# A change to a kernel

A Trainium2 kernel in Tile. Each change is traced through the code before it is run; then its result is given, and at the end why.

## The inputs

From the reference program:

~~~python
D_MODEL = 1024
BATCH = 1
SEQ = 512
DEPTH = 2
CTX_LEN = 256
GRID_W = 64
A_WIDTH = 512
A_GROUPS = 4
CHUNK = 128
B_HEADS = 8
B_QK_DIM = 64
B_V_DIM = 2 * B_QK_DIM
B_WIDTH = B_HEADS * B_V_DIM
QK_COLS = 2 * B_HEADS * B_QK_DIM
Q_BLOCK = 128
ROPE_THETA = 10000.0
C_WIDTH = 512
CONV_W = 3
N_BRANCH = 3
D_FF = 2816
EPS = 1e-6
A_U = 0
A_V = A_U + A_WIDTH
B_Q = A_V + A_WIDTH
B_K = B_Q + QK_COLS
B_V = B_K + QK_COLS
C_IN = B_V + B_WIDTH
GATE = C_IN + 3 * C_WIDTH
IN_COLS = GATE + N_BRANCH * D_MODEL
kernel_name = 'hybrid_sgu_diffattn_shortconv_dit'
_drawn_inputs = setup_inputs
def setup_inputs(seed: int = 0) -> dict:
    key = jax.random.key(seed)
    ks = jax.random.split(key, 32)
    D = D_MODEL
    def nrm(k, shape, scale):
        return jax.random.normal(k, shape, jnp.float32) * scale
    return {
        'x': nrm(ks[0], (BATCH, SEQ, D), 1.0),
        'c': nrm(ks[1], (BATCH, D), 1.0),
        'ctx': nrm(ks[2], (BATCH, CTX_LEN, D), 1.0),
        'c_ctx': nrm(ks[3], (D,), 1.0),
        'ada_w': nrm(ks[4], (DEPTH, D, 6 * D), 0.5 * D ** -0.5),
        'ada_b': nrm(ks[5], (DEPTH, 6 * D), 0.02),
        'norm1_g': 1.0 + nrm(ks[6], (DEPTH, D), 0.02),
        'norm2_g': 1.0 + nrm(ks[7], (DEPTH, D), 0.02),
        'w_in': nrm(ks[8], (DEPTH, D, IN_COLS), D ** -0.5),
        'sgu_ln_g': 1.0 + nrm(ks[9], (DEPTH, A_WIDTH), 0.02),
        'sgu_w': nrm(ks[10], (DEPTH, A_GROUPS, CHUNK, CHUNK), CHUNK ** -0.5),
        'sgu_b': 1.0 + nrm(ks[11], (DEPTH, A_GROUPS, CHUNK), 0.02),
        'q_norm_g': 1.0 + nrm(ks[12], (DEPTH, B_QK_DIM), 0.02),
        'k_norm_g': 1.0 + nrm(ks[13], (DEPTH, B_QK_DIM), 0.02),
        'lam_q1': nrm(ks[14], (DEPTH, B_QK_DIM), 0.1),
        'lam_k1': nrm(ks[15], (DEPTH, B_QK_DIM), 0.1),
        'lam_q2': nrm(ks[16], (DEPTH, B_QK_DIM), 0.1),
        'lam_k2': nrm(ks[17], (DEPTH, B_QK_DIM), 0.1),
        'subln_g': 1.0 + nrm(ks[18], (DEPTH, B_V_DIM), 0.02),
        'conv_w': nrm(ks[19], (DEPTH, CONV_W, C_WIDTH), CONV_W ** -0.5),
        'w_br_a': nrm(ks[20], (DEPTH, A_WIDTH, D), A_WIDTH ** -0.5),
        'w_br_b': nrm(ks[21], (DEPTH, B_WIDTH, D), B_WIDTH ** -0.5),
        'w_br_c': nrm(ks[22], (DEPTH, C_WIDTH, D), C_WIDTH ** -0.5),
        'w_out': nrm(ks[23], (DEPTH, D, D), D ** -0.5),
        'ffn_up': nrm(ks[24], (DEPTH, D, 2 * D_FF), D ** -0.5),
        'ffn_conv_w': nrm(ks[25], (DEPTH, CONV_W, 2 * D_FF), CONV_W ** -0.5),
        'ffn_conv_b': nrm(ks[26], (DEPTH, 2 * D_FF), 0.02),
        'ffn_down': nrm(ks[27], (DEPTH, D_FF, D), D_FF ** -0.5),
    }
def setup_inputs(seed=0):
    import zlib
    import numpy as np
    out = dict(_drawn_inputs(seed))
    spreads = {}
    factors = {'norm1_g': 4.613,
     'norm2_g': 17.838,
     'sgu_ln_g': 50.845,
     'sgu_b': 50.054,
     'q_norm_g': 32.15,
     'k_norm_g': 27.687,
     'lam_q1': 3.558,
     'lam_k1': 11.266,
     'lam_q2': 3.613,
     'lam_k2': 4.852,
     'subln_g': 200.0,
     'ffn_conv_b': 21.031}
    for name, (base, spread) in spreads.items():
        noise = np.random.default_rng([zlib.crc32(name.encode()), seed]).standard_normal(out[name].shape)
        drawn = base * np.exp(spread * noise) if base else spread * noise
        out[name] = __import__('jax').numpy.asarray(drawn.astype(out[name].dtype))
    for name, factor in factors.items():
        out[name] = (out[name] * factor).astype(out[name].dtype)
    return out
~~~

## The kernel

This version passes the check below. Parts that the changes do not touch are left out, as marked.

~~~python
import math
from contextlib import ExitStack
from itertools import islice
import numpy as np
import concourse.bass as bass
import concourse.tile as tile
from concourse import mybir
from concourse.masks import make_identity
F32 = mybir.dt.float32
F32R = mybir.dt.float32r
I32 = mybir.dt.int32
AF = mybir.ActivationFunctionType
ALU = mybir.AluOpType
AX = mybir.AxisListType
PSUM = bass.MemoryType.PSUM
DRAM = bass.MemoryType.DRAM
NL, NC, T, D = 512, 256, 768, 1024
NH, QD, VD = 8, 64, 128
FF = 2816
NFT = FF // 128
EPS = 1e-6
GROUPS = [(0, 8), (8, 16), (16, 22)]
C_U, C_VS, C_Q, C_K, C_V, C_C, C_G = 0, 512, 1024, 2048, 3072, 4096, 5632
PC_ADAB, PC_N1, PC_N2, PC_CW, PC_FW, PC_FB, PC_SUB, PC_LNG = 0, 48, 56, 64, 76, 208, 252, 253
PC_N = 257
RW_QG, RW_KG, RW_QS, RW_KS, RW_LAM, RW_N = 0, 64, 128, 192, 256, 512
N_HALF = 2 * (NH * 3 + 12 + 4 + 4 + 24 + 8 + 8 + 8 + 44 + 24)
N_ADA = 8 * 24
N_LAST = 3
def weave(*gens):
    act = [[g, 0.0, float(tot)] for g, tot in gens]
    while act:
        act.sort(key=lambda e: e[1] / e[2])
        e = act[0]
        try:
            e[1] += next(e[0])
        except StopIteration:
            act.remove(e)
class Stream:
    def __init__(self, nc, dram, pool, rbufs, sbufs):
        self.nc, self.dram, self.pool = nc, dram, pool
        self.rbufs, self.sbufs = rbufs, sbufs
        self.lo_eng = nc.vector
        self.keys, self.loaded, self.split = [], 0, 0
        self.raw, self.hl = {}, {}
    def load_to(self, n):
        n = min(n, N_HALF)
        while self.loaded < n:
            i = self.loaded
            t = self.pool.tile([128, 1024], F32, tag="wraw", bufs=self.rbufs, name="wraw")
            self.nc.sync.dma_start(t, self.dram[i])
            self.raw[i] = t
            self.loaded += 1
    def split_to(self, n):
        n = min(n, N_HALF)
        while self.split < n:
            i = self.split
            self.load_to(i + 1)
            raw = self.raw.pop(i)
            hi = self.pool.tile([128, 1024], F32R, tag="whi", bufs=self.sbufs, name="whi")
            lo = self.pool.tile([128, 1024], F32R, tag="wlo", bufs=self.sbufs, name="wlo")
            self.nc.scalar.copy(hi, raw)
            self.lo_eng.tensor_tensor(lo, raw, hi.bitcast(F32), ALU.subtract)
            self.hl[i] = (hi, lo)
            self.split += 1
    def take(self, *key, ahead=1):
        i = len(self.keys)
        self.keys.append(key)
        self.split_to(i + 1 + ahead)
        self.load_to(i + 1 + ahead + self.rbufs)
        return self.hl.pop(i)
    def ahead(self):
        i = len(self.keys) + 2
        self.split_to(i)
        self.load_to(i + self.rbufs)
class Raw:
    def __init__(self, nc, dram, pool, bufs):
        self.nc, self.dram, self.pool, self.bufs, self.limit = nc, dram, pool, bufs, 0
        self.keys, self.loaded, self.raw = [], 0, {}
    def load_to(self, n):
        while self.loaded < min(n, self.limit):
            i = self.loaded
            t = self.pool.tile([128, 512], F32, tag="araw", bufs=self.bufs, name="araw")
            self.eng.dma_start(t, self.dram[i])
            self.raw[i] = t
            self.loaded += 1
    def start(self, pool, chunks, bufs, eng):
        self.eng = eng
        self.pool, self.bufs = pool, bufs
        self.limit = len(self.keys) + 8 * chunks
        self.load_to(len(self.keys) + min(bufs, 2))
    def take(self, *key):
        i = len(self.keys)
        self.keys.append(key)
        self.load_to(i + 1)
        return self.raw.pop(i)
class Net:
    def __init__(self, tc, d, out):
        self.tc, self.nc, self.d, self.out = tc, tc.nc, d, out
        self.later, self.pre = [], {}
        self.np = 0
    def rsqrt(self, pool, v, n, tag):
        y = pool.tile([128, n], F32, tag=tag + "y", bufs=1, name="rsy")
        t = pool.tile([128, n], F32, tag=tag + "t", bufs=1, name="rst")
        nv = pool.tile([128, n], F32, tag=tag + "n", bufs=1, name="rsn")
        self.rsqrt_in(y, v, t, nv)
        return y
    def rsqrt_in(self, y, v, t, nv):
        nc = self.nc
        nc.vector.tensor_scalar(y.bitcast(I32), v.bitcast(I32), 1, None, ALU.logical_shift_right)
        nc.vector.tensor_scalar(y.bitcast(I32), y.bitcast(I32), -1, 0x5F3759DF, ALU.mult, ALU.add)
        nc.vector.tensor_scalar(nv, v, -0.5, None, ALU.mult)
        for _ in range(3):
            nc.vector.tensor_tensor(t, y, y, ALU.mult)
            nc.vector.tensor_tensor(t, t, nv, ALU.mult)
            nc.vector.scalar_tensor_tensor(y, t, 1.5, y, ALU.add, ALU.mult)
    def split(self, hi, lo, x):
        self.nc.scalar.copy(hi, x)
        self.nc.vector.tensor_tensor(lo, x, hi.bitcast(F32), ALU.subtract)
    def gemm(self, w, ks, xs, segs, pss, c0=0, first=True, last=True):
        nc = self.nc
        hi, lo = w
        n = len(ks)
        for i, k in enumerate(ks):
            hh = hi[:, (c0 + k) * 128:(c0 + k + 1) * 128]
# ... lines 126 to 133 left out
    def fm(self, key, ks=None, xs=None, segs=None, w=None, c0=0, ahead=True):
        if key in self.pre:
            self.flush()
            return self.pre.pop(key)
        segs = segs or self.segs
        w = w or self.ws.take(*key)
        pss = [self.mm.tile([128, 512], F32, tag="mm", name="mm") for _ in segs]
        self.gemm(w, ks or list(range(8)), xs or self.h, segs, pss, c0)
        if ahead:
            self.ws.ahead()
            self.flush()
        return pss
    def flush(self):
        todo, self.later = self.later, []
        for f in todo:
            f()
    def ada_fin(self, cols, l, n):
        for s, c in enumerate(cols):
            self.nc.vector.tensor_tensor(self.mod[l][s][:, 4 * n:4 * n + 4], c,
                                         self.pc[l][:, PC_ADAB + 4 * n:PC_ADAB + 4 * n + 4], ALU.add)
    def ada_pe(self, l, n):
        nc = self.nc
        ps = self.ad.tile([128, 512], F32, tag="ad", name="ad")
        for q in range(8):
            raw = self.ast.take(l, n, q)
            nc.tensor.matmul(ps[0:2, :], lhsT=self.silu[:, q, :], rhs=raw, start=(q == 0), stop=(q == 7))
            self.ast.load_to(len(self.ast.keys) + self.ast.bufs)
            if q < 7:
                yield 1000
        rows = self.small.tile([2, 512], F32, tag="adarow", bufs=1, name="adarow")
        nc.scalar.copy(rows, ps[0:2, :])
        yield 1000
        def fin():
            pt = self.ad.tile([128, 512], F32, tag="ad", name="ad")
            for i in range(4):
                nc.tensor.transpose(pt[:, 2 * i:2 * i + 2], rows[:, i * 128:(i + 1) * 128], self.ident[0:2, 0:2])
            pv = pt[:, 0:8].rearrange("p (i s) -> p s i", s=2)
            self.ada_fin([pv[:, s, :] for s in range(2)], l, n)
        yield fin
    def ada_dve(self, l, n):
        nc = self.nc
        ns = 2 if l == 0 or n < 4 else 1
        acc = [self.ast.pool.tile([128, 512], F32, tag=f"aacc{s}", bufs=2, name="aacc") for s in range(ns)]
        for q in range(8):
            raw = self.ast.take(l, n, q)
            for s in range(ns):
                sc = self.silu[:, q, s:s + 1]
                if q == 0:
                    nc.vector.tensor_scalar(acc[s], raw, sc, None, ALU.mult)
                else:
                    nc.vector.scalar_tensor_tensor(acc[s], raw, sc, acc[s], ALU.mult, ALU.add)
            self.ast.load_to(len(self.ast.keys) + self.ast.bufs)
            yield 500 * ns
        def fin():
            pt = self.ad.tile([128, 512], F32, tag="ad", name="ad")
            for s in range(ns):
                for i in range(4):
                    nc.tensor.matmul(pt[:, 4 * s + i:4 * s + i + 1], lhsT=acc[s][:, i * 128:(i + 1) * 128],
                                     rhs=self.ones[:, 0:1], start=True, stop=True)
            self.ada_fin([pt[:, 4 * s:4 * s + 4] for s in range(ns)], l, n)
        yield fin
    def ada_chunks(self, f, lst):
        pend = None
        for l, n in lst:
            for i, r in enumerate(f(l, n)):
                if pend and i == 1:
                    pend()
                    pend = None
                if callable(r):
                    pend = r
                else:
                    yield r
        if pend:
            pend()
        yield 500
    def scales(self, l, which):
        nc = self.nc
        g = self.pc[l][:, (PC_N1, PC_N2)[which]:(PC_N1, PC_N2)[which] + 8]
        b0 = 24 * which
        res = []
        for s in range(2 if l == 0 or which == 0 else 1):
            a = self.small.tile([128, 8], F32, tag=f"A{s}", bufs=2, name="acol")
            nc.vector.scalar_tensor_tensor(a, self.mod[l][s][:, b0 + 8:b0 + 16], 1.0, g, ALU.add, ALU.mult)
            res.append((a, self.mod[l][s][:, b0:b0 + 8]))
        return res
    def sq_acc(self, pool, k, x, o, m):
        nc = self.nc
        if k == 0:
            if o == 0:
                self.acc = pool.tile([128, T], F32, tag="nacc", bufs=1, name="nacc")
            nc.scalar.activation(self.acc[:, o:o + m], x, AF.Square)
        else:
            s = pool.tile([128, T], F32, tag="nsq", bufs=2, name="nsq")
            nc.scalar.activation(s[:, o:o + m], x, AF.Square)
            nc.vector.tensor_tensor(self.acc[:, o:o + m], self.acc[:, o:o + m], s[:, o:o + m], ALU.add)
    def norm_stat(self, o, m):
        nc = self.nc
        nb = m // 128
        ps = self.ad.tile([128, 512], F32, tag="ad", name="st")
        for b in range(nb):
            nc.tensor.matmul(ps[:, b * 128:(b + 1) * 128], lhsT=self.acc[:, o + b * 128:o + (b + 1) * 128],
                             rhs=self.ones, start=True, stop=True)
        v = self.small.tile([128, nb], F32, tag=f"nv{nb}", bufs=2, name="nv")
        nc.vector.tensor_scalar(v, ps.rearrange("p (b c) -> p b c", c=128)[:, 0:nb, 0], 1.0 / D, EPS, ALU.mult, ALU.add)
        return self.rsqrt(self.small, v, nb, f"n{nb}")
    def norm_rows(self, dst, r, m):
        nc = self.nc
        ps = self.ad.tile([128, 512], F32, tag="ad", name="st")
        for b in range(m // 128):
            nc.tensor.matmul(ps[:, b * 128:(b + 1) * 128], lhsT=r[:, b:b + 1].to_broadcast([128, 128]),
                             rhs=self.ident, start=True, stop=True)
        nc.scalar.copy(dst, ps[:, :m])
    def norm_h(self):
        self.h = []
        for k in range(8):
            hh = self.slots.tile([128, T], F32R, tag=f"H{2 * k}", name="hh")
            hl = self.slots.tile([128, T], F32R, tag=f"H{2 * k + 1}", name="hl")
            self.h.append((hh, hl))
    def norm_apply(self, tmp, sc, xs, rb, seg):
        nc = self.nc
        o, m, s = seg
        a, b = sc[s]
        def scaled(k):
            t = tmp()[:, :m]
            nc.vector.scalar_tensor_tensor(t, xs[k], a[:, k:k + 1], rb, ALU.mult, ALU.mult)
            return t
# ... lines 260 to 267 left out
    def parts(self):
        return [(0, 512, 0), (512, 256, 1)] if len(self.segs) == 2 else [(0, 256, 0), (256, 256, 0)]
    def boundary(self, pool, l, which, xt, pkeys, segs, tail=None, xb=None, tmpb=None):
        parts = self.parts()
# ... lines 272 to 274 left out
        tmp = lambda: pool.tile([128, T], F32, tag="nsq", bufs=2, name="nt")
        rb = pool.tile([128, T], F32, tag="rb", bufs=1, name="rb")
# ... lines 277 to 279 left out
        if tail:
            tkeys, ks, xs, resid = tail
            lo_eng, self.ws.lo_eng = self.ws.lo_eng, self.nc.gpsimd
            ws = [self.ws.take(*key, ahead=0 if i else len(tkeys) - 1) for i, key in enumerate(tkeys)]
            m0 = 8 - len(tkeys)
            for i, w in enumerate(ws):
                ps = self.mm.tile([128, 512], F32, tag="mm", name="mm")
                self.gemm(w, ks, xs, [parts[0]], [ps])
                resid(m0 + i, parts[0], ps)
            for i, w in enumerate(ws):
                ps = self.mm.tile([128, 512], F32, tag="mm", name="mm")
# ... lines 291 to 305 left out
        for k in range(8):
            for i, key in enumerate(pkeys):
                if k == 0:
                    ws.append(self.ws.take(*key, ahead=0))
                    pss.append([self.mm.tile([128, 512], F32, tag="mm", name="mm")])
# ... lines 311 to 322 left out
        if both:
            if len(segs) == 2:
                for p in pss:
                    p.append(self.mm.tile([128, 512], F32, tag="mm", name="mm"))
# ... lines 327 to 336 left out
    def attn_load(self, l):
        nc = self.nc
        rl = self.slots.tile([128, T], F32, tag="A7", name="rl")
        nc.gpsimd.dma_start(rl[:, 0:RW_N], self.d["rows"][l:l + 1, :].to_broadcast([128, RW_N]))
        cs = self.slots.tile([128, T], F32, tag="B0", name="cs")[:, 0:512].rearrange("p (i b c) -> p i b c", i=2, b=4)
        nc.gpsimd.dma_start(cs, self.d["rope"])
        return rl, cs
    def attn_setup(self, l, pool, rl, cs):
        nc = self.nc
        row = rl[:, 0:RW_N]
        self.cosg = pool.tile([128, 2, 8, 64], F32, tag="cosg", name="cosg")
        self.sing = pool.tile([128, 2, 8, 64], F32, tag="sing", name="sing")
        self.gqk = pool.tile([128, 2, 64], F32, tag="gqk", name="gqk")
# ... lines 350 to 361 left out
        ls = pool.tile([128, 2], F32, tag="ls", name="ls")
        nc.vector.tensor_reduce(ls, lt, AX.X, ALU.add)
        nc.scalar.activation(ls, ls, AF.Exp)
        self.neglam = self.small.tile([128, 1], F32, tag="neglam", bufs=2, name="neglam")
        lam_init = 0.8 - 0.6 * math.exp(-0.3 * l)
        nc.vector.tensor_scalar(self.neglam, ls[:, 1:2], ls[:, 0:1], -lam_init, ALU.subtract, ALU.add)
    def qk_proj(self, l, h, pool, st):
# ... lines 369 to 371 left out
        zs = pool.tile([128, 2, 6, 128], F32, tag="zs", bufs=1, name="zs")
        ss = pool.tile([128, 3, 8], F32, tag="ss", bufs=1, name="ss")
        def stats(c):
            q0 = 0 if l == 0 or c < 2 else 1
            sq = pool.tile([128, 2, 256], F32, tag="rt", bufs=2, name="sq")
            nc.scalar.activation(sq[:, q0:], zs[:, q0:, 2 * c:2 * c + 2, :].rearrange("p q b c -> p q (b c)"), AF.Square)
            nc.vector.tensor_reduce(ss[:, c, 4 * q0:], sq[:, q0:].rearrange("p q (s c) -> p (q s) c", c=64), AX.X, ALU.add)
        for b in range(6 if l == 0 else 4):
            ps = self.mm.tile([128, 512], F32, tag="mm", name="mm")
# ... lines 381 to 396 left out
        if l == 1:
            ps = self.mm.tile([128, 512], F32, tag="mm", name="mm")
# ... lines 399 to 408 left out
            kc = pool.tile([128, 2, 4, 64], F32, tag="ry", bufs=2, name="kc").rearrange("p q s c -> p (q s c)")[:, :256]
            nc.scalar.copy(kc, ps[:, :256])
            yield 1300
            pt = self.mm.tile([128, 512], F32, tag="mm", name="mmT")
# ... lines 413 to 418 left out
    def qk_norm(self, l, h, pool, st):
        nc = self.nc
        ssf = st["ss"].rearrange("p c s -> p (c s)")
        if l == 1:
            nc.vector.memset(ssf[:, 16:20], 1.0)
        nc.vector.tensor_scalar(ssf, ssf, 1.0 / QD, EPS, ALU.mult, ALU.add)
        st["r"] = self.rsqrt(pool, ssf, 24, "qk")
    def qk_rope(self, l, c, pool, st):
# ... lines 427 to 432 left out
        yt = pool.tile([128, 2, 4, 64], F32, tag="ry", bufs=2, name="ry")
        y = yt[:, q0:]
        if c < 2:
            t2 = pool.tile([128, 2, 4, 64], F32, tag="rt", bufs=2, name="rt")
# ... lines 437 to 444 left out
        if q0 == 0:
            qs = pool.tile([128, 4, 192], F32R, tag="qs", bufs=2, name="qs")
# ... lines 447 to 449 left out
        ks = pool.tile([128, 4, 128], F32R, tag="ks", bufs=2, name="ks")
# ... lines 451 to 453 left out
    def qk_tr(self, l, h, pool, st):
        nc = self.nc
        qT = pool.tile([128, 2, 2, T], F32R, tag="qT", bufs=1, name="qT")
        kT = [self.slots.tile([128, T], F32R, tag=f"B{1 + a}", name="kT") for a in range(2)]
        st["rope", 1] = self.qk_rope(l, 1, pool, st)
        yield 1500
        for c in range(3):
            qs, ks = st.pop(("rope", c))
            t0 = c * 256
            for v in range(3):
                if v < 2 and c == 2 and l == 1:
                    continue
                pt = self.mm.tile([128, 512], F32R, tag="mm", name="mmT")
# ... lines 467 to 480 left out
    def v_proj(self, l, h, pool, st):
        nc = self.nc
        w = self.ws.take("v", l, h)
        zv = self.slots.tile([128, T], F32, tag="B0", name="zv")
        for o, m, _ in ((0, 512, 0), (512, 256, 1)):
            ps = self.mm.tile([128, 512], F32, tag="mm", name="mm")
# ... lines 487 to 495 left out
    def v_tr(self, l, h, pool, st):
        nc = self.nc
        zv = st["zv"]
        vh = pool.tile([128, 6, 128], F32R, tag="vh", bufs=1, name="vh")
        vl = pool.tile([128, 6, 128], F32R, tag="vl", bufs=1, name="vl")
        st["vh"], st["vl"] = vh, vl
        for b0, nb in ((0, 4), (4, 2)):
            pt = self.mm.tile([128, 512], F32, tag="mm", name="mmT")
# ... lines 504 to 509 left out
    def c_fill(self, l, pool, scr):
# ... lines 511 to 514 left out
        def half(b, i, evac):
# ... lines 516 to 521 left out
            for o, m, _ in segs:
                ps = self.mm.tile([128, 512], F32, tag="mm", name="mm")
# ... lines 524 to 530 left out
        def mul(dst):
            def f(o, m, ps):
                nc.vector.tensor_tensor(dst[:, o:o + m], dst[:, o:o + m], ps[:, :m], ALU.mult)
            return f
        ps = {}
        def first(i):
            ps[i] = self.slots.tile([128, T], F32, tag=("A4", "A5", "B7", "B7")[i], name="cp")
            return half(1, i, lambda o, m, q: nc.scalar.copy(ps[i][:, o:o + m], q[:, :m]))
# ... lines 539 to 542 left out
        for i in range(4):
# ... lines 544 to 547 left out
            c = pool().tile([128, T], F32, tag="cc", bufs=1, name="cc")
# ... lines 549 to 551 left out
    def scores(self, pool, st, t0, k0, nk):
        nc = self.nc
        mn = self.small.tile([128, 2], F32, tag="mn", bufs=2, name="mn")
        sm = self.small.tile([128, 2], F32, tag="sm", bufs=2, name="sm")
        p, ss = [], []
        for a in range(2):
            if a == 0 or nk > 512:
                s = self.sp.tile([128, 1024], F32, tag="S", name="S")
# ... lines 560 to 568 left out
        for a in range(2):
            if nk > 256:
                nc.vector.tensor_reduce(mn[:, a:a + 1], ss[a], AX.X, ALU.min)
            if self.np % 3 < 2:
                pa = self.slots.tile([128, T], F32, tag=f"B{3 + 2 * (self.np % 3) + a}", name="pa")
            else:
                pa = pool.tile([128, T], F32, tag=f"p{a}", bufs=1, name="pa")
# ... lines 576 to 580 left out
    def combine(self, p, sm, nk):
        nc = self.nc
        rc = self.small.tile([128, 2], F32, tag="rc", bufs=2, name="rc")
        nc.vector.reciprocal(rc, sm)
        c1 = self.small.tile([128, 1], F32, tag="c1", bufs=2, name="c1")
        nc.vector.tensor_scalar(p[0][:, :nk], p[0][:, :nk], rc[:, 0:1], None, ALU.mult)
        nc.vector.tensor_tensor(c1, rc[:, 1:2], self.neglam, ALU.mult)
        nc.vector.scalar_tensor_tensor(p[1][:, :nk], p[1][:, :nk], c1, p[0][:, :nk], ALU.mult, ALU.add)
        return p[1]
    def to_at(self, st, a, nk, j, pool):
        nc = self.nc
        if j == 0:
            st["ah"] = pool.tile([128, 6, 256], F32R, tag="ah", bufs=1, name="ah")
            st["al"] = pool.tile([128, 6, 256], F32R, tag="al", bufs=1, name="al")
        for b0 in range(0, nk // 128, 4):
            nb = min(4, nk // 128 - b0)
            pt = self.mm.tile([128, 512], F32, tag="mm", name="mmT")
# ... lines 598 to 604 left out
    def av(self, st, kt0, nkt, yb, t0):
        nc = self.nc
        po = self.mm.tile([128, 512], F32, tag="mm", name="mmT")
        for i in range(nkt):
            vh, vl = st["vh"][:, kt0 + i, :], st["vl"][:, kt0 + i, :]
            nc.tensor.matmul(po[:, :256], lhsT=vh, rhs=st["ah"][:, i, :], start=(i == 0), stop=False)
            nc.tensor.matmul(po[:, :256], lhsT=vh, rhs=st["al"][:, i, :], start=False, stop=False)
            nc.tensor.matmul(po[:, :256], lhsT=vl, rhs=st["ah"][:, i, :], start=False, stop=(i == nkt - 1))
        nc.scalar.copy(yb[:, t0:t0 + 256], po[:, :256])
    def attn(self, l, h, pool, st):
        yb = self.slots.tile([128, T], F32, tag=f"A{h}", name="yb")
# ... lines 616 to 634 left out
    def subln(self, l, pool):
# ... lines 636 to 640 left out
        zsel = pool.tile([128, T], F32R, tag="yk", name="zsel")
        nc.vector.memset(zsel.bitcast(F32)[:, 0:256], 0.0)
        nc.vector.memset(zsel.bitcast(F32)[:, 127:128], 1.0)
        def square(h):
            q = self.slots.tile([128, T], F32, tag=("B6", "B7")[h % 2], name="ssq")
            nc.scalar.activation(q[:, :n], self.yb[h][:, :n], AF.Square)
            hi = pool.tile([128, T], F32R, tag="yk", name="sqh")
            lo = pool.tile([128, T], F32R, tag="yk", name="sql")
            self.split(hi[:, :n], lo[:, :n], q[:, :n])
            sq[h] = hi, lo
# ... lines 651 to 653 left out
        pss = [self.ad.tile([128, 512], F32, tag="ad", name="ssum") for _ in segs]
# ... lines 655 to 662 left out
        v, y, t, nv = [pool.tile([128, T], F32, tag="yk", name="srs") for _ in range(4)]
# ... lines 664 to 666 left out
        rh = pool.tile([128, T], F32R, tag="yk", name="rh")
        rl = pool.tile([128, T], F32R, tag="yk", name="rl")
        self.split(rh[:, :n], rl[:, :n], y[:, :n])
        yield 5000
        for h in range(8):
            sel = self.identr[:, h:h + 1].to_broadcast([128, 128])
            for o, m, _ in segs:
                ps = self.mm.tile([128, 512], F32, tag="mm", name="mm")
# ... lines 675 to 679 left out
    def conv(self, dst, src, w, bias, segs, srcs=None):
        nc = self.nc
        for i, (o, m, _) in enumerate(segs):
            s = src[:, o:o + m] if srcs is None else srcs[i][:, :m]
            if bias is None:
                nc.scalar.activation(dst[:, o:o + m], s, AF.Identity, scale=w[1])
            else:
                nc.scalar.activation(dst[:, o:o + m], s, AF.Identity, scale=w[1], bias=bias)
            nc.vector.scalar_tensor_tensor(dst[:, o + 1:o + m], s[:, :m - 1], w[0], dst[:, o + 1:o + m],
                                           ALU.mult, ALU.add)
            nc.vector.scalar_tensor_tensor(dst[:, o:o + m - 1], s[:, 1:], w[2], dst[:, o:o + m - 1],
                                           ALU.mult, ALU.add)
    def load_c(self, l, pool, scr):
# ... lines 693 to 695 left out
        for i in range(4):
            c = self.slots.tile([128, T], F32, tag=f"B{i}", name="cl")
# ... lines 698 to 700 left out
        for i in range(4):
            c = cl[i]
            yh = pool.tile([128, T], F32R, tag="yk", name="yh")
            yl = pool.tile([128, T], F32R, tag="yk", name="yl")
# ... lines 705 to 707 left out
    def branch_a(self, l, pool):
# ... lines 709 to 713 left out
        wst = pool.tile([128, 4, 128], F32, tag="wst", name="wst")
        nc.gpsimd.dma_start(wst, self.d["wst"][l])
        bb = pool.tile([128, 4, 128], F32, tag="bb", name="bb")
        nc.gpsimd.dma_start(bb, self.d["sgub"][l:l + 1].to_broadcast([128, 4, 128]))
        vg = []
        for i in range(4):
            pv = self.fm(("vs", l, i))
            v = self.slots.tile([128, T], F32, tag=f"B{i}", name="vg")
# ... lines 722 to 725 left out
        vt = pool.tile([128, 6, 512], F32, tag="vt", name="vt")
        mv = pool.tile([128, 6, 2], F32, tag="mv", name="mv")
        self.ya = []
        us = {}
        def ugate(g):
            pu = self.fm(("u", l, g))
            u = self.slots.tile([128, T], F32, tag=("B4", "B5")[g % 2], name="ug")
            for (o, m, _), ps in zip(segs, pu):
                nc.scalar.activation(u[:, o:o + m], ps[:, :m], AF.Gelu_apprx_tanh)
            us[g] = u
        ugate(0)
        yield 7800
        for b in range(nb):
            pt = self.mm.tile([128, 512], F32, tag="mm", name="mm")
# ... lines 740 to 742 left out
            st6 = pool.tile([128, 6], F32, tag="st6", bufs=2, name="st6")
            nc.vector.bn_stats(st6, vt[:, b, :])
            nc.vector.bn_aggr(mv[:, b, :], st6)
        ve = pool.tile([128, nb], F32, tag="ve", name="ve")
# ... lines 747 to 752 left out
        for g in range(4):
            mx = self.slots.tile([128, T], F32, tag=("B6", "B7")[g % 2], name="mx")
            lng = pc[:, PC_LNG + g:PC_LNG + g + 1]
            for o, m, _ in segs:
                ps = self.mm.tile([128, 512], F32, tag="mm", name="mm")
# ... lines 758 to 765 left out
            yh = pool.tile([128, T], F32R, tag="yk", name="yh")
            yl = pool.tile([128, T], F32R, tag="yk", name="yl")
# ... lines 768 to 778 left out
    def gate(self, l, b, j, pool):
        nc = self.nc
        pg = self.fm(("g", l, b, j))
        s = pool.tile([128, T], F32, tag="t1", bufs=2, name="sg")
        for (o, m, _), ps in zip(self.segs, pg):
            nc.scalar.activation(s[:, o:o + m], ps[:, :m], AF.Sigmoid)
        return s
    def merge_ac(self, l, pool):
        nc = self.nc
        segs = self.segs
        n = sum(s[1] for s in segs)
        self.mp = []
        for j in range(8):
            sa = self.gate(l, 0, j, pool)
            yield 7800
            w = self.ws.take("wac", l, j)
            pa = self.fm(None, ks=[0, 1, 2, 3], xs=self.ya, w=w, c0=0)
            mp = self.slots.tile([128, T], F32, tag=f"B{j}", name="mp")
            for (o, m, _), ps in zip(segs, pa):
                nc.vector.tensor_tensor(mp[:, o:o + m], sa[:, o:o + m], ps[:, :m], ALU.mult)
            pcx = self.fm(None, ks=[0, 1, 2, 3], xs=self.yc, w=w, c0=4)
            yield 7800
            sc = self.gate(l, 2, j, pool)
            for (o, m, _), ps in zip(segs, pcx):
                nc.vector.tensor_tensor(sc[:, o:o + m], sc[:, o:o + m], ps[:, :m], ALU.mult)
            nc.gpsimd.tensor_tensor(mp[:, :n], mp[:, :n], sc[:, :n], ALU.add)
            self.mp.append(mp)
            yield 7800
    def merge_b(self, l, pool):
        nc = self.nc
        segs = self.segs
        n = sum(s[1] for s in segs)
        ybs = []
        for h in range(8):
            yh = pool.tile([128, T], F32R, tag="yk", name="ybh")
            yl = pool.tile([128, T], F32R, tag="yk", name="ybl")
            self.split(yh[:, :n], yl[:, :n], self.yb[h][:, :n])
            ybs.append((yh, yl))
        self.m = []
        for j in range(8):
            sb = self.gate(l, 1, j, pool)
            yield 7800
            pb = self.fm(("wb", l, j), xs=ybs)
            for (o, m, _), ps in zip(segs, pb):
                nc.vector.tensor_tensor(sb[:, o:o + m], sb[:, o:o + m], ps[:, :m], ALU.mult)
            nc.gpsimd.tensor_tensor(sb[:, :n], sb[:, :n], self.mp[j][:, :n], ALU.add)
            mh = self.slots.tile([128, T], F32R, tag=f"A{j}", name="mh")
            ml = self.slots.tile([128, T], F32R, tag=f"B{j}", name="ml")
            self.split(mh[:, :n], ml[:, :n], sb[:, :n])
            self.m.append((mh, ml))
            yield 7800
    def residual(self, dst, x, ps, g, j, seg):
        _, m, s = seg
        self.nc.vector.scalar_tensor_tensor(dst, ps[:, :m], self.mod[self.l][s][:, g + j:g + j + 1], x,
                                            ALU.mult, ALU.add)
    def w_out(self, l, pool, xt):
        def resid(j, p, ps):
            x = xt[j][:, p[0]:p[0] + p[1]]
            self.residual(x, x, ps, 16, j, p)
            self.sq_acc(pool, j, x, *p[:2])
        for j in range(8 - N_LAST):
            po = self.fm(("wo", l, j), xs=self.m)
            for s, ps in zip(self.segs, po):
                resid(j, s, ps)
        return [("wo", l, j) for j in range(8 - N_LAST, 8)], list(range(8)), self.m, resid
    def ffn(self, l, pool, resid):
        nc = self.nc
        segs = self.segs
        n = sum(s[1] for s in segs)
        pc = self.pc[l]
        for gi, (j0, j1) in enumerate(GROUPS):
            act = []
            for j in range(j0, j1):
                cs = []
                for v in range(2):
                    pu = self.fm(("up", l, v, j))
                    c = pool.tile([128, T], F32, tag=f"c{v}", bufs=2, name="cv")
                    f = NFT * v + j
                    self.conv(c, None, [pc[:, PC_FW + 44 * q + f:PC_FW + 44 * q + f + 1] for q in range(3)],
                              pc[:, PC_FB + f:PC_FB + f + 1], segs, pu)
                    cs.append(c)
                    if v == 0:
                        self.later.append(lambda c=c: nc.scalar.activation(c[:, :n], c[:, :n], AF.Silu))
                        yield 7800
                def glu(cs=cs, i=j - j0):
                    nc.gpsimd.tensor_tensor(cs[1][:, :n], cs[1][:, :n], cs[0][:, :n], ALU.mult)
                    ah = self.slots.tile([128, T], F32R, tag=f"A{i}", name="ah")
                    al = self.slots.tile([128, T], F32R, tag=f"B{i}", name="al")
                    self.split(ah[:, :n], al[:, :n], cs[1][:, :n])
                    act.append((ah, al))
                if j < j1 - 1:
                    self.later.append(glu)
                else:
                    glu()
                yield 7800
            ks = list(range(j1 - j0))
            for mt in range(8 - N_LAST if gi == 2 and l == 0 else 8):
                pd = self.fm(("dn", l, gi, mt), ks=ks, xs=act)
                for s, ps in zip(segs, pd):
                    resid(mt, s, ps, gi == 2)
                yield 7800
        self.tail = [("dn", l, gi, mt) for mt in range(8 - N_LAST, 8)], ks, act, lambda *a: resid(*a, True)
    def run(self):
        tc, nc, d = self.tc, self.nc, self.d
        S_FULL, S_LAT = ((0, 512, 0), (512, 256, 1)), ((0, 512, 0),)
        def psum_all():
            es = ExitStack()
            self.ad = es.enter_context(tc.tile_pool(name="ad", bufs=2, space=PSUM))
            self.mm = es.enter_context(tc.tile_pool(name="mm", bufs=6, space=PSUM))
            return es
        def run(g):
            for _ in g:
                pass
        with tc.tile_pool(name="const", bufs=1) as const, tc.tile_pool(name="w", bufs=1) as wp, \
                tc.tile_pool(name="slots", bufs=1) as slots, tc.tile_pool(name="scr", bufs=1, space=DRAM) as scr:
            self.slots, self.small = slots, const
            cc = const.tile([128, 8, 2], F32, name="cc")
            nc.scalar.dma_start(cc, d["cc"])
            self.silu = const.tile([128, 8, 2], F32, name="silu")
            nc.scalar.activation(self.silu, cc, AF.Silu)
            self.ws = Stream(nc, d["w"], wp, 2, 3)
            self.ast = Raw(nc, d["ada"], None, 0)
            self.ident = const.tile([128, 128], F32, name="ident")
            make_identity(nc, self.ident)
            self.identr = const.tile([128, 128], F32R, name="identr")
            nc.scalar.copy(self.identr, self.ident)
            self.ones = const.tile([128, 128], F32, name="ones")
            nc.vector.memset(self.ones, 1.0)
            self.pc, self.mod = [], []
            for l in range(2):
                t = const.tile([128, PC_N], F32, name=f"pc{l}")
                nc.scalar.dma_start(t, d["pcol"][l])
                self.pc.append(t)
                self.mod.append([const.tile([128, 48], F32, name=f"mod{l}{s}") for s in range(2)])
            xscr = scr.tile([8, 128, NL], F32, name="xscr")
            cscr = self.cscr = scr.tile([4, 128, T], F32, name="cscr")
            self.yb = [None] * 8
            xpool = tc.tile_pool(name="x0", bufs=1)
            xp = xpool.__enter__()
            xt = []
            mmp = psum_all()
            def load_x():
                t = xp.tile([128, T], F32, tag=f"x{len(xt)}", name="x")
                nc.sync.dma_start(t, d["xT"][len(xt)])
                xt.append(t)
            self.ast.start(xp, 4, 14, nc.sync)
            for k in range(4):
                self.ast.load_to(3 * k + 3)
                load_x()
            ada0 = self.ada_chunks(self.ada_pe, [(0, n) for n in range(4)])
            for k in range(8):
                for _ in range(3):
                    next(ada0)
                if len(xt) < 8:
                    load_x()
                for o, m, _ in S_FULL:
                    self.sq_acc(xp, k, xt[k][:, o:o + m], o, m)
            self.ws.load_to(2)
            self.segs = S_FULL
            self.ws.split_to(2)
            run(ada0)
            tabs = self.attn_load(0)
            tail = xb = None
            ada_m = {0: [(0, n) for n in range(4, 12)], 1: [(1, n) for n in range(4, 12)]}
            ada_f = {0: [(1, n) for n in range(4)], 1: []}
            for l in range(2):
                segs = S_LAT if l else S_FULL
                ap = None
                gb = self.boundary(xp, l, 0, xt, [("c", l, b, i) for b, i in ((1, 0), (2, 0), (1, 1))], segs, tail, xb,
                                   lambda: ap.tile([128, 512], F32, tag="rt", bufs=2, name="nt"))
# ... lines 949 to 955 left out
                with tc.tile_pool(name="attn", bufs=1) as ap, tc.tile_pool(name="pmm", bufs=4, space=PSUM) as self.mm, \
                        tc.tile_pool(name="ps", bufs=2, space=PSUM) as self.sp:
                    self.ws.lo_eng = nc.gpsimd
                    st = [dict() for _ in range(8)]
                    def fill(count):
                        while count:
                            g = next(cgen, None)
                            if g is None:
                                return
                            yield from g
                            count -= 1
                    chalf = 7800 if l == 0 else 5200
                    def project(h):
                        yield from self.qk_proj(l, h, ap, st[h])
                        vp = self.v_proj(l, h, ap, st[h])
                        yield next(vp)
                        self.qk_norm(l, h, ap, st[h])
                        yield next(vp)
                        yield next(vp)
                        st[h]["rope", 0] = self.qk_rope(l, 0, ap, st[h])
                        yield from vp
                    def turn(h, count):
                        weave((self.qk_tr(l, h, ap, st[h]), 6800), (fill(count), count * chalf))
                        run(self.v_tr(l, h, ap, st[h]))
# ... lines 980 to 996 left out
                self.subg = const.tile([128, 1], F32, tag="subg", bufs=1, name="subg")
                nc.vector.tensor_scalar(self.subg, self.pc[l][:, PC_SUB:PC_SUB + 1], 1.0 - lam_init, None, ALU.mult)
                with tc.tile_pool(name="yk", bufs=16) as yk:
                    class PP:
                        def __init__(self, tmp):
                            self.tmp = tmp
                        def tile(self, shape, dt, tag=None, bufs=None, name=None):
                            if tag == "yk":
                                return yk.tile(shape, dt, tag=tag, name=name)
                            return self.tmp.tile(shape, dt, tag=tag, bufs=bufs or 1, name=name)
                    with tc.tile_pool(name="tmpa", bufs=1) as tmp:
                        pp = PP(tmp)
                        weave((self.branch_a(l, pp), 62000), (self.subln(l, pp), 17000))
                    with tc.tile_pool(name="tmpb", bufs=1) as tmp:
                        pp = PP(tmp)
                        def merge():
                            yield from self.merge_ac(l, pp)
                            yield from self.merge_b(l, pp)
                        self.ast.start(tmp, len(ada_m[l]), 3, nc.gpsimd)
                        weave((merge(), 312000), (self.ada_chunks(self.ada_dve, ada_m[l]), 9000 * len(ada_m[l]) + 1000))
                xpool = tc.tile_pool(name=f"x{l + 1}", bufs=1)
                xp = xpool.__enter__()
                xt = []
                n = sum(s[1] for s in self.segs)
                for k in range(8):
                    t = xp.tile([128, T], F32, tag=f"x{k}", name="x")
                    nc.gpsimd.dma_start(t[:, :n], d["xT"][k] if l == 0 else xscr[k])
                    xt.append(t)
                tail = self.w_out(l, xp, xt)
                self.boundary(xp, l, 1, xt, [("up", l, 0, 0), ("up", l, 1, 0), ("up", l, 0, 1)], self.segs, tail)
                with tc.tile_pool(name="ff", bufs=1) as fp:
                    xb = []
                    def resid(mt, s, ps, last, l=l):
                        o, m, _ = s
                        x = y = xt[mt][:, o:o + m]
                        if last and l == 0 and o:
                            if not xb:
                                for tag in ("A6", "B6", "B7"):
                                    t = slots.tile([128, T], F32, tag=tag, name="xb")
# ... lines 1036 to 1038 left out
                        if last and l == 0:
                            if o == 0:
                                nc.sync.dma_start(xscr[mt], x)
                            self.sq_acc(xp, mt, y, o, m)
                        elif last:
                            nc.sync.dma_start(self.out[mt], x)
                    self.ast.start(fp, len(ada_f[l]), 3, nc.gpsimd)
                    weave((self.ffn(l, fp, resid), 530000),
                          (self.ada_chunks(self.ada_dve, ada_f[l]), 10000 * len(ada_f[l]) + 1000))
                tail = self.tail
            mmp.close()
            xpool.__exit__(None, None, None)
        assert len(self.ws.keys) == N_HALF and len(self.ast.keys) == N_ADA, (len(self.ws.keys), len(self.ast.keys))
def build(nc, shapes):
    d = {n: nc.dram_tensor(n, s, F32, kind="ExternalInput").ap() for n, s in shapes.items()}
    out = nc.dram_tensor("outT", (8, 128, NL), F32, kind="ExternalOutput").ap()
    with tile.TileContext(nc) as tc:
        net = Net(tc, d, out)
        with tc.manual_schedule():
            net.run()
    return net
SHAPES = {
    "w": (N_HALF, 128, 1024), "ada": (N_ADA, 128, 512), "cc": (128, 8, 2), "xT": (8, 128, T),
    "pcol": (2, 128, PC_N), "rows": (2, RW_N), "rope": (128, 2, 4, 64), "wst": (2, 128, 4, 128), "sgub": (2, 4, 128),
}
def d_perm():
    return np.array([a * 32 + s * 16 + f for s in range(2) for a in range(2) for f in range(16)])
def rope_tables():
    tok = np.arange(NL)
    pos = np.stack([tok // 64, tok % 64], 1).astype(np.float32)
    inv = (np.float32(10000.0) ** (-np.arange(16, dtype=np.float32) / np.float32(16))).astype(np.float32)
    ang = (pos[:, :, None] * inv).reshape(NL, 32).astype(np.float64)
    cos, sin = np.cos(ang).astype(np.float32), np.sin(ang).astype(np.float32)
    c = np.concatenate([cos, cos], 1)
    s = np.concatenate([-sin, sin], 1)
    t = np.stack([c, s], 0).reshape(2, 4, 128, 64)
    return np.ascontiguousarray(t.transpose(2, 0, 1, 3))
def ktile(a):
    k, n = a.shape[0] // 128, a.shape[1]
    return a.reshape(k, 128, n).transpose(1, 0, 2).reshape(128, k * n)
def half_of(key, x):
# ... lines 1080 to 1082 left out
    if kind == "qk":
        h, part = key[2], key[3]
        cols = np.concatenate([b + a * 512 + h * 64 + dp for b in (C_Q, C_K) for a in range(2)])
        return ktile(w[part * 512:(part + 1) * 512][:, cols])
    if kind == "v":
        return ktile(w[:, C_V + key[2] * 128:C_V + (key[2] + 1) * 128])
    if kind == "c":
        c0 = C_C + key[2] * 512 + key[3] * 128
        return ktile(w[:, c0:c0 + 128])
    if kind == "vs":
        c0 = C_VS + key[2] * 128
        return ktile(w[:, c0:c0 + 128])
    if kind == "u":
        c0 = C_U + key[2] * 128
        return ktile(w[:, c0:c0 + 128])
    if kind == "g":
        c0 = C_G + key[2] * 1024 + key[3] * 128
        return ktile(w[:, c0:c0 + 128])
    if kind == "wac":
        j = key[2]
        return np.concatenate([ktile(x["w_br_a"][l][:, j * 128:(j + 1) * 128]),
                               ktile(x["w_br_c"][l][:, j * 128:(j + 1) * 128])], 1)
    if kind == "wb":
        return ktile(x["w_br_b"][l][:, key[2] * 128:(key[2] + 1) * 128])
    if kind == "wo":
        return ktile(x["w_out"][l][:, key[2] * 128:(key[2] + 1) * 128])
    if kind == "up":
        c0 = key[2] * FF + key[3] * 128
        return ktile(x["ffn_up"][l][:, c0:c0 + 128])
    assert kind == "dn"
    j0, j1 = GROUPS[key[2]]
    return ktile(x["ffn_down"][l][j0 * 128:j1 * 128, key[3] * 128:(key[3] + 1) * 128])
def cols(a):
    return a.reshape(-1, 128).T
def layout(x, net):
    f = np.float32
    ar = {}
    wt = np.zeros(SHAPES["w"], f)
    for i, key in enumerate(net.ws.keys):
        t = half_of(key, x)
        wt[i, :, :t.shape[1]] = t
    ar["w"] = wt
    ad = np.zeros(SHAPES["ada"], f)
    for i, (l, n, q) in enumerate(net.ast.keys):
        ad[i] = x["ada_w"][l][q * 128:(q + 1) * 128, n * 512:(n + 1) * 512]
    ar["ada"] = ad
    ar["cc"] = np.stack([x["c"][0], x["c_ctx"]], 0).reshape(2, 8, 128).transpose(2, 1, 0)
    ar["xT"] = np.concatenate([x["x"][0], x["ctx"][0]], 0).T.reshape(8, 128, T)
    dp = d_perm()
    sw = np.concatenate([dp[32:], dp[:32]])
# ... lines 1133 to 1143 left out
def kernel(**inputs):
    import concourse.bacc as bacc
    from concourse.bass_utils import run_bass_kernel_spmd
    x = {n: np.asarray(a) for n, a in inputs.items()}
    nc = bacc.Bacc("TRN2", target_bir_lowering=False, num_devices=1)
    net = build(nc, SHAPES)
    r = run_bass_kernel_spmd(nc, [layout(x, net)], core_ids=[0])
    o = r.results[0]["outT"]
    return np.ascontiguousarray(o.reshape(D, NL).T).reshape(1, NL, D)
~~~

## The check

Each version is built for the chip and then run in the instruction-level simulator with its race detector on. The run must end, and the outputs must be finite and agree with the reference within bounds. A version can fail by a data race, a semaphore race, a deadlock, NaN or inf, wrong values, a read of memory that it has not written, or a refusal by the build. The simulator fills memory that was never written with NaN and refuses most reads of bytes that still belong to an earlier tile. Tile gives a tile its slot at its first write; tiles of one tag take their slots in the order in which the code first writes them, while other ready work may be reordered; a deadlock over slots is found when the kernel is built.

## Change 1, to the kernel above

~~~diff
--- before.py
+++ after.py
@@ -25,7 +25,7 @@
 PC_N = 257
 RW_QG, RW_KG, RW_QS, RW_KS, RW_LAM, RW_N = 0, 64, 128, 192, 256, 512
 N_HALF = 2 * (NH * 3 + 12 + 4 + 4 + 24 + 8 + 8 + 8 + 44 + 24)
-N_ADA = 8 * 24
+N_ADA = 4 * 24
 N_LAST = 3
 def weave(*gens):
     act = [[g, 0.0, float(tot)] for g, tot in gens]
@@ -80,14 +80,14 @@
     def load_to(self, n):
         while self.loaded < min(n, self.limit):
             i = self.loaded
-            t = self.pool.tile([128, 512], F32, tag="araw", bufs=self.bufs, name="araw")
+            t = self.pool.tile([128, 1024], F32, tag="araw", bufs=self.bufs, name="araw")
             self.eng.dma_start(t, self.dram[i])
             self.raw[i] = t
             self.loaded += 1
     def start(self, pool, chunks, bufs, eng):
         self.eng = eng
         self.pool, self.bufs = pool, bufs
-        self.limit = len(self.keys) + 8 * chunks
+        self.limit = len(self.keys) + 4 * chunks
         self.load_to(len(self.keys) + min(bufs, 2))
     def take(self, *key):
         i = len(self.keys)
@@ -155,7 +155,9 @@
         nc = self.nc
         ps = self.ad.tile([128, 512], F32, tag="ad", name="ad")
         for q in range(8):
-            raw = self.ast.take(l, n, q)
+            if q % 2 == 0:
+                two = self.ast.take(l, n, q // 2)
+            raw = two[:, q % 2 * 512:q % 2 * 512 + 512]
             nc.tensor.matmul(ps[0:2, :], lhsT=self.silu[:, q, :], rhs=raw, start=(q == 0), stop=(q == 7))
             self.ast.load_to(len(self.ast.keys) + self.ast.bufs)
             if q < 7:
@@ -175,7 +177,9 @@
         ns = 2 if l == 0 or n < 4 else 1
         acc = [self.ast.pool.tile([128, 512], F32, tag=f"aacc{s}", bufs=2, name="aacc") for s in range(ns)]
         for q in range(8):
-            raw = self.ast.take(l, n, q)
+            if q % 2 == 0:
+                two = self.ast.take(l, n, q // 2)
+            raw = two[:, q % 2 * 512:q % 2 * 512 + 512]
             for s in range(ns):
                 sc = self.silu[:, q, s:s + 1]
                 if q == 0:
@@ -183,7 +187,7 @@
                 else:
                     nc.vector.scalar_tensor_tensor(acc[s], raw, sc, acc[s], ALU.mult, ALU.add)
             self.ast.load_to(len(self.ast.keys) + self.ast.bufs)
-            yield 500 * ns
+            yield 1000
         def fin():
             pt = self.ad.tile([128, 512], F32, tag="ad", name="ad")
             for s in range(ns):
@@ -921,9 +925,9 @@
                 t = xp.tile([128, T], F32, tag=f"x{len(xt)}", name="x")
                 nc.sync.dma_start(t, d["xT"][len(xt)])
                 xt.append(t)
-            self.ast.start(xp, 4, 14, nc.sync)
+            self.ast.start(xp, 4, 7, nc.sync)
             for k in range(4):
-                self.ast.load_to(3 * k + 3)
+                self.ast.load_to(k + 2)
                 load_x()
             ada0 = self.ada_chunks(self.ada_pe, [(0, n) for n in range(4)])
             for k in range(8):
@@ -1012,7 +1016,7 @@
                         def merge():
                             yield from self.merge_ac(l, pp)
                             yield from self.merge_b(l, pp)
-                        self.ast.start(tmp, len(ada_m[l]), 3, nc.gpsimd)
+                        self.ast.start(tmp, len(ada_m[l]), 2, nc.gpsimd)
                         weave((merge(), 312000), (self.ada_chunks(self.ada_dve, ada_m[l]), 9000 * len(ada_m[l]) + 1000))
                 xpool = tc.tile_pool(name=f"x{l + 1}", bufs=1)
                 xp = xpool.__enter__()
@@ -1042,7 +1046,7 @@
                             self.sq_acc(xp, mt, y, o, m)
                         elif last:
                             nc.sync.dma_start(self.out[mt], x)
-                    self.ast.start(fp, len(ada_f[l]), 3, nc.gpsimd)
+                    self.ast.start(fp, len(ada_f[l]), 2, nc.gpsimd)
                     weave((self.ffn(l, fp, resid), 530000),
                           (self.ada_chunks(self.ada_dve, ada_f[l]), 10000 * len(ada_f[l]) + 1000))
                 tail = self.tail
@@ -1058,7 +1062,7 @@
             net.run()
     return net
 SHAPES = {
-    "w": (N_HALF, 128, 1024), "ada": (N_ADA, 128, 512), "cc": (128, 8, 2), "xT": (8, 128, T),
+    "w": (N_HALF, 128, 1024), "ada": (N_ADA, 128, 1024), "cc": (128, 8, 2), "xT": (8, 128, T),
     "pcol": (2, 128, PC_N), "rows": (2, RW_N), "rope": (128, 2, 4, 64), "wst": (2, 128, 4, 128), "sgub": (2, 4, 128),
 }
 def d_perm():
@@ -1124,7 +1128,7 @@
     ar["w"] = wt
     ad = np.zeros(SHAPES["ada"], f)
     for i, (l, n, q) in enumerate(net.ast.keys):
-        ad[i] = x["ada_w"][l][q * 128:(q + 1) * 128, n * 512:(n + 1) * 512]
+        ad[i] = ktile(x["ada_w"][l][q * 256:(q + 1) * 256, n * 512:(n + 1) * 512])
     ar["ada"] = ad
     ar["cc"] = np.stack([x["c"][0], x["c_ctx"]], 0).reshape(2, 8, 128).transpose(2, 1, 0)
     ar["xT"] = np.concatenate([x["x"][0], x["ctx"][0]], 0).T.reshape(8, 128, T)
~~~

### Trace

1. The diff, hunk by hunk.
 - `N_ADA` goes from 192 to 96.
 - `Raw.load_to`: tag `araw` becomes [128, 1024] F32, 4 KiB per partition instead of 2 KiB.
 - `start`: `limit` counts 4 tiles per chunk.
 - `ada_pe` and `ada_dve`: one `take` per even q; `raw` is a 512-column half of `two`.
 - `ada_dve` yields 1000 instead of `500 * ns`.
 - First `start`: 7 bufs (was 14), and the preload calls become `load_to(k + 2)`.
 - The two `start` calls on `nc.gpsimd`: bufs 2 (was 3).
 - `SHAPES["ada"]` is (N_ADA, 128, 1024); `layout` packs 256 weight rows per entry through `ktile`.

2. Counts. The chunks are 4 (start), 8 and 4 for l=0, 8 and 0 for l=1: 24 chunks, 4 takes each, 96 keys. The assert against `N_ADA` agrees. Limits run 16, 48, 64, 96, so every entry is loaded.

3. Data layout. `ktile` on a 256 by 512 block gives k=2 and a (128, 1024) result: columns 0 to 511 hold rows 256q' to 256q'+127, columns 512 to 1023 the next 128. At q=5, `take(l, n, 2)` covers rows 512 to 767, and the slice 512:1024 is rows 640 to 767, which is k-tile 5. It pairs with `self.silu[:, 5, :]`. Correct for q=0 and q=7 as well. The matmul's rhs is still 512 F32 columns into one bank, with the same start and stop flags. `two` is bound at q=0, before its first use.

4. Space. The first pool holds 7 × 4 = 28 KiB, as 14 × 2 did. The later pools go from 6 KiB to 8 KiB. The growth is small, and the total cannot be formed from the printed lines.

5. First phase and slots. `start` loads tiles 0 and 1, and the loop reaches `load_to(5)`, giving tiles 0 to 4. At q=0, `take` leaves one key, the first half of tile 0 is read, then `self.ast.load_to(len(self.ast.keys) + self.ast.bufs)` asks for 1+7=8 tiles: 5, 6 and 7. Seven slots hold tiles 0 to 6, so tile 7 needs the slot of tile 0. Is tile 0 finished? No: q=1 still reads `two[:, 512:1024]`, and that matmul is written after the DMA. Before the change the single read of the tile came before the reload. Now the write of tile i+bufs stands in the code ahead of the last read of tile i.

6. Does that close a cycle in the first phase? The DMA for tile 7 sits on the sync queue and waits for the q=1 matmul on TensorE. That matmul needs tile 0, already loaded, and `silu`. If only per-engine order counts, TensorE advances and the DMA follows. If slots are handed out in strict written order under `tc.manual_schedule()`, the write of tile 7 cannot get a slot, since the release of tile 0 hangs on a later instruction. The printed code does not show which holds.

7. The DVE phase has bufs 2 on gpsimd. At even q on tile i, `load_to(i + 3)` issues the DMA of tile i+2, whose slot is tile i's. Its wait stands on the gpsimd queue: the Trainium skill's DMA page says that DMA engines do not wait on semaphores, the issuing sequencer does. So later gpsimd work stands behind it. Can the odd-q DVE read then depend on such work?

8. Weave for l=0. Merge has 40 steps of 7800 against 312000, 2.5 % each. Ada has 64 q-steps of 1000 against 73000, 1.37 % each. Before merge step s, ceil((s−1) × 1.825) ada steps have run. `merge_ac` uses steps 1 to 24; in `merge_b`, step 26+2j holds the add and the split. Step 26 follows 46 ada steps, last index 45, odd: harmless. Step 28 follows 50, last 49, odd: harmless. Step 30 follows 53, last index 52, which is chunk 6, q=4, even.

9. At that point tile 26 of this phase is half read, and tile 28 is below the limit of 32, so its DMA has been issued on gpsimd and waits for tile 26. Merge step 30 then writes `nc.gpsimd.tensor_tensor(sb[:, :n], sb[:, :n], self.mp[j][:, :n], ALU.add)` and `self.split(mh[:, :n], ml[:, :n], sb[:, :n])`, whose lo part is an `nc.vector.tensor_tensor` reading `sb`. Then ada q=5 writes its DVE reads of tile 26.

10. The chain in written order: gpsimd DMA of tile 28 waits for the DVE q=5 reads; these stand behind the DVE lo subtract in the strict FIFO of VectorE; that subtract waits for the gpsimd add; the add stands behind the DMA. That is a closed cycle, whichever engine `lo_eng` names. Hoisting the DVE q=5 read ahead of the split, or the add ahead of the DMA, would break it. Those are ready work that a free scheduler could move, but `with tc.manual_schedule():` encloses the whole net.

11. Could the early reload be stale data rather than a hang? The release of a tile depends on all its accessors, so the DMA cannot overwrite the half still to be read: no race and no foreign read follows.

12. Remaining places. The yield of 1000 only alters pacing: for l=1 8 × 8 × 1000 + 500 stays under 73000. `ada_f[1]` is empty, so `load_to` does nothing there. `acc` has 2 bufs and `fin` is still called at i == 1. The left-out part of `layout` cannot be read, but the changed line is whole.

13. Weighing. Indices, counts and packing hold. The riskiest point is the reload issued at even q ahead of the odd-q read, first at tile 7 with 7 slots, then on gpsimd with 2 slots, where written order forms a cycle. If the order is kept as written, the build is expected to report a slot deadlock; if the scheduler is free to move ready reads, the version would pass. The manual schedule makes the first more likely.

Verdict before the run: it deadlocks (chance of passing: 27 in 100).

### Result

The version deadlocked.

~~~text
DeadlockException: Deadlock detected!
Tile araw_8918 (needed by I-8919, InstDMACopy from kernel.py::84) is waiting for a slot of tag 'araw' (without tag= or offset=, a tile's tag is its name) of pool 'tmpb' (bufs=2); all of that tag's slots are held by araw_8773, araw_8853.
Tile wraw_9043 (needed by I-9044, InstDMACopy from kernel.py::51) is waiting for a slot of tag 'wraw' (without tag= or offset=, a tile's tag is its name) of pool 'w' (bufs=2); all of that tag's slots are held by wraw_8911, wraw_8974.
If the tiles on a line above must be live at the same time, raise bufs= for their tag or give some of them another tag.
  line 1153, in kernel: net = build(nc, SHAPES)
  line 1059, in build: with tile.TileContext(nc) as tc:
~~~

## Trying a fix

Steps 5 and 7 to 10 found it: araw_8918 in `tmpb` is the even-q reload, waiting on araw_8773 and araw_8853 with bufs=2; wraw_9043 is likely stalled behind it. The patch moves the reload behind the odd-q read, in `ada_dve` and also in `ada_pe`.

~~~diff
--- before.py
+++ after.py
@@ -160,5 +160,6 @@
             raw = two[:, q % 2 * 512:q % 2 * 512 + 512]
             nc.tensor.matmul(ps[0:2, :], lhsT=self.silu[:, q, :], rhs=raw, start=(q == 0), stop=(q == 7))
-            self.ast.load_to(len(self.ast.keys) + self.ast.bufs)
+            if q % 2 == 1:
+                self.ast.load_to(len(self.ast.keys) + self.ast.bufs)
             if q < 7:
                 yield 1000
@@ -187,5 +188,6 @@
                 else:
                     nc.vector.scalar_tensor_tensor(acc[s], raw, sc, acc[s], ALU.mult, ALU.add)
-            self.ast.load_to(len(self.ast.keys) + self.ast.bufs)
+            if q % 2 == 1:
+                self.ast.load_to(len(self.ast.keys) + self.ast.bufs)
             yield 1000
         def fin():
~~~

After an odd q both halves of tile i have been read, so the DMA of tile i+bufs waits only for reads written before it, with 7 slots and with 2. Counts stay at 96, since `take` is still called once per even q. `tmpb` keeps its 2 KiB growth per partition; the printed tiles suggest that it fits, though left-out allocations make that uncertain. A second fault hidden behind the deadlock seems unlikely, as indices and packing were traced as correct. Chance of passing: 93 in 100.

The patched version passed the check.

The run shows that the build finds an order without a deadlock and that the outputs in the simulator agree with the reference; the patched version was not run on a chip. The patch cures the fault for the check. It gives up only the even-q reload, which now comes one step later. No run tested the hunk in `ada_pe` alone. Another mend on the same lines, which no run tried, would ask for one tile fewer, `self.ast.bufs - 1`, whose slot belonged to a finished tile.

## Why change 1 failed

A slot is freed only after all accessors of its tile; that is Tile's release rule. A reload written ahead of the last read of the tile whose slot it takes therefore waits for that read. This is a deadlock only if the read in turn waits for the reload itself or for work that stands behind it. In `ada_dve` the change writes the reload at even q, ahead of the odd-q read, on the gpsimd queue that also carries adds of the merge. In the passing kernel all reads of an `araw` tile are written in one loop trip, one matmul in `ada_pe` and `ns` vector instructions in `ada_dve`, and the reload follows them.

On a chip. The build stops while the instructions are being ordered, so no program exists and nothing reaches a chip.

The trace in hindsight. Steps 7 to 10 decided it, and their arithmetic for merge step 30 and ada index 52 holds on a recount. Step 6 left open whether the sync reload in `ada_pe` closes a cycle; the message names slots of `tmpb` and `w` and none of `x0`, and the q=1 matmul needs tile 0, already loaded, so the early reload there only waited and closed no cycle. The doubt over a free scheduler in steps 10 and 13 is settled for this build: the reads were not moved ahead. The message names no blocked add and does not say which chunk stopped, so the link through `merge_b` is likely and the exact merge step stays unconfirmed.

To carry over. When the reads of one loaded tile are spread over several loop trips, see whether the prefetch reusing its slot is written before the last read. If it is, and the order is kept as written, as under `tc.manual_schedule()`, follow what stands behind that DMA on its issuing queue: the order is a deadlock if the remaining read depends on that DMA or on any of it, directly or through the order of its own engine, and otherwise the DMA only waits.
